# A change to a kernel

A Trainium2 kernel in Tile. Each change is traced through the code before it is run; then its result is given, and at the end why.

## The inputs

From the reference program:

~~~python
D_MODEL = 1024
BATCH = 1
SEQ = 1024
DEPTH = 1
CHUNK = 64
D_MIX = D_MODEL
HEAD_DIM = 64
N_HEADS_A = 8
N_HEADS_B = 8
D_A = N_HEADS_A * HEAD_DIM
D_B = N_HEADS_B * HEAD_DIM
SG_BLOCK = 128
Q_BLOCK = 128
D_FF = 2816
CONV_W = 3
EPS = 1e-6
D_IN = 2 * D_A + 3 * D_B + N_HEADS_B
DEPTH_2 = 2
GRID_W = 64
CTX_LEN = 256
A_HEADS = D_MODEL // (2 * HEAD_DIM)
A_WIDTH = A_HEADS * 2 * HEAD_DIM
A_IN_WIDTH = 4 * A_WIDTH
B_HEADS = D_MODEL // HEAD_DIM
B_KV_HEADS = 4
B_GROUP = B_HEADS // B_KV_HEADS
B_WIDTH = B_HEADS * HEAD_DIM
B_KV_WIDTH = B_KV_HEADS * HEAD_DIM
B_IN_WIDTH = 2 * B_WIDTH + 2 * B_KV_WIDTH
MIX_WIDTH = A_WIDTH
WINDOW = 128
BAND = Q_BLOCK + 2 * WINDOW
ROPE_THETA = 10000.0
NORM_EPS = 1e-6
SUBLN_EPS = 1e-5
NEG_INF = -1e30
ATTN_SCALE = HEAD_DIM ** -0.5
N_A_LAYERS = (DEPTH_2 + 1) // 2
N_B_LAYERS = DEPTH_2 // 2
_drawn_inputs = setup_inputs
def setup_inputs(seed=0):
    out = dict(first_inputs(seed))
    for name, value in second_inputs(seed + 1).items():
        if name != "x":
            out[name + "_2"] = value
    return out
def setup_inputs(seed=0):
    import zlib
    import numpy as np
    out = dict(_drawn_inputs(seed))
    spreads = {}
    factors = {'norm_mix_g': 3.295,
     'sg_ln_g': 7.86,
     'norm_ffn_g': 4.504,
     'b_conv': 4.303,
     'norm_final_g': 2.705,
     'b_mod_2': 4.468,
     'norm_g_2': 5.507,
     'a_lambda_q1_2': 7.545,
     'a_lambda_k1_2': 8.0,
     'a_subln_g_2': 7.719,
     'b_sink_2': 8.0,
     'final_g_2': 2.742}
    for name, (base, spread) in spreads.items():
        noise = np.random.default_rng([zlib.crc32(name.encode()), seed]).standard_normal(out[name].shape)
        drawn = base * np.exp(spread * noise) if base else spread * noise
        out[name] = __import__('jax').numpy.asarray(drawn.astype(out[name].dtype))
    for name, factor in factors.items():
        out[name] = (out[name] * factor).astype(out[name].dtype)
    return out
~~~

## The kernel

This version passes the check below. Parts that the changes do not touch are left out, as marked.

~~~python
from contextlib import ExitStack
import numpy as np
import concourse.bass as bass
import concourse.tile as tile
from concourse import mybir
F32 = mybir.dt.float32
F32R = mybir.dt.float32r
AF = mybir.ActivationFunctionType
ALU = mybir.AluOpType
AX = mybir.AxisListType
PSUM = bass.MemoryType.PSUM
DRAM = bass.MemoryType.DRAM
P = 128
T = 1024
D = 1024
KC = D // P
NB = T // P
CTX = 256
TT = CTX + T
FF_PAIRS = 22
FF_GROUPS = (3, 3, 3, 3, 3, 3, 4)
NEG = -1e30
BIG_NEG = -3.0e38
EARLY = 0
NF = 4
# ... lines 26 to 35 stand in the diff
LAM_INIT = 0.2
def body(tc, a, stop=None):
    nc = tc.nc
    top = ExitStack()
    with top:
        cp = top.enter_context(tc.tile_pool(name="const", bufs=1))
        ps = top.enter_context(tc.tile_pool(name="ps", bufs=1, space=PSUM))
        dr = top.enter_context(tc.tile_pool(name="dr", bufs=1, space=DRAM))
        prog = Prog(tc, nc, a, cp, ps, dr, stop)
        prog.run()
        prog.xpool.close()
# ... lines 47 to 55 stand in the diff
    def order(self, names):
        return self.tc.manual_schedule(engines={getattr(mybir.EngineType, n) for n in names.split()}) if names else ExitStack()
    def pool(self, name, bufs=1, side=None):
        return self.tc.tile_pool(name=name, bufs=bufs, side=side, reuse_waits="tile")
    def big(self):
        return self.ps.tile([P, 1024], F32, tag="big", name="big", bufs=2)
    def sm(self):
        return self.ps.tile([P, 512], F32, tag="sm", name="sm", bufs=3)
    def acc(self):
        return self.ps.tile([P, 512], F32, tag="acc", name="accp", bufs=1)
    def open_w(self):
        self.wstack = ExitStack()
        self.wpool = self.wstack.enter_context(self.pool("W"))
    def const(self, key, shape, dtype=F32, eng=None):
        t = self.cp.tile(list(shape), dtype, name="c_" + key)
        (eng or self.nc.sync).dma_start(t, self.a[key])
        return t
    def lo(self, eng, out, src, hi):
        eng.tensor_tensor(out, src, hi.bitcast(F32), ALU.subtract)
    def setup(self):
        nc = self.nc
        self.cols = {}
        self.cols["g_mix"] = self.const("g_mix", (P, KC), eng=nc.sync)
        self.ones = self.cp.tile([P, P], F32, name="ones")
        nc.vector.memset(self.ones, 1.0)
        self.mhalf = self.cp.tile([P, 16], F32, name="mhalf")
        nc.vector.memset(self.mhalf, -0.5)
    def setup2(self):
        nc = self.nc
        self.ident = self.const("ident", (P, P))
        for key in ("g_ffn", "g_fin1", "g_n0", "g_n1", "g_fin2"):
            self.cols[key] = self.const(key, (P, KC))
        self.mods = []
        for l in range(2):
            self.mods.append(self.cp.tile([P, 24, 2], F32, name=f"mod{l}"))
        self.bmod = [self.const(f"b_mod{l}", (P, 24)) for l in range(2)]
        self.cvec = self.cp.tile([P, 2, KC], F32, name="cvec")
        nc.sync.dma_start(self.cvec, self.a["cvec"])
        nc.scalar.activation(self.cvec, self.cvec, AF.Silu)
    def weights(self, src, shape, tag="w", raw_bufs=2, bufs=2, pool=None, parts=None):
# ... lines 96 to 98 left out
        nc.sync.dma_start(raw, src)
        (p0, t0, b0), (p1, t1, b1) = parts or ((pool, tag + "h", bufs), (pool, tag + "l", bufs))
        hi = p0.tile(shape, F32R, tag=t0, name="wh", bufs=b0)
        lo = p1.tile(shape, F32R, tag=t1, name="wl", bufs=b1)
        nc.scalar.copy(hi, raw)
        self.lo(nc.gpsimd, lo, raw, hi)
        return hi, lo
    def tok_banks(self, ts, width, odd=0):
        if odd:
            return ts, [(self.sm() if i < 3 else self.acc())[:, 0:width] for i in range(len(ts))]
        bg = [self.big() for _ in range((len(ts) + 1) // 2)]
# ... lines 110 to 119 left out
    def gemm_tok(self, lhs, src, groups, width, evac, first=None):
        for i, ts in enumerate(groups):
            if i or first is None:
                bank = self.tok_banks(ts, width, i % 2)
                for kk in range(KC // 2):
                    self.tok_step(bank, self.weights(src(kk), [P, 2, width]), lhs, kk)
            else:
                bank = first
            for t, o in zip(*bank):
                evac(t, o)
    def split_t(self, pool, mode, tp, hi, lo, w):
        nc = self.nc
        if mode == 0:
            nc.scalar.copy(hi, tp)
# ... lines 134 to 139 left out
        nc.scalar.copy(tv, tp)
        if mode == 3:
            z = self.zero[:, 0:w]
# ... lines 143 to 145 left out
        else:
            nc.scalar.copy(hi, tv)
        self.lo(nc.gpsimd, lo, tv, hi)
    def sumsq(self, pool, acc, chunk, k, w, scale=None, tag="sq"):
        nc = self.nc
        if k == 0:
            self.nc.scalar.activation(acc, chunk, AF.Square, **({} if scale is None else {"scale": scale}))
            return
        sq = pool.tile([P, w], F32, tag=tag, name="sq", bufs=2)
        nc.scalar.activation(sq, chunk, AF.Square, **({} if scale is None else {"scale": scale}))
        nc.vector.tensor_tensor(acc, acc, sq, ALU.add)
# ... lines 157 to 167 left out
    def rows(self, pool, r, n):
# ... lines 169 to 173 left out
        t = pool.tile([2 * n, P], F32R, tag="rows", name="rows", bufs=1)
        self.nc.vector.tensor_copy(t, tp[0:2 * n, 0:P])
        return t
    def spread(self, out, t, erow, b0, b1):
        for b in range(b0, b1):
            self.nc.tensor.matmul(out[:, (b - b0) * P:(b - b0 + 1) * P], erow[:, b, :], t, start=True, stop=True)
    def bcast(self, pool, out, r, n):
        for b0 in range(0, n, 4):
            w = min(4, n - b0)
            rr = pool.tile([P, 4, P], F32, tag="rr", name="rr", bufs=1)
            self.nc.vector.tensor_copy(rr[:, 0:w], r[:, b0:b0 + w].unsqueeze(2).broadcast_to([P, w, P]))
# ... lines 185 to 187 left out
            self.nc.scalar.copy(out[:, b0 * P:(b0 + w) * P], o[:, 0:w * P])
    def dump(self, key):
        if self.stop == key:
# ... lines 191 to 211 left out
    def mix(self):
# ... lines 213 to 220 left out
        with ExitStack() as st:
            fa, first, mask, ca = self.mix_in(st, qd, kd, vd, cd)
# ... lines 223 to 225 left out
            def part(n, h, box={}):
                if h == 0:
                    box["w"] = self.weights(a["w_out"][n][:, 0:4, :], [P, 4, P])
                wh, wl = box["w"]
                o = self.sm()
                sl = slice(h * 512, (h + 1) * 512)
                for i in range(4):
                    for j, (w, m) in enumerate(((wh, ca[i][0]), (wh, ca[i][1]), (wl, ca[i][0]))):
                        nc.tensor.matmul(o, w[:, i, :], m[:, sl], start=(i == 0 and j == 0), stop=(i == 3 and j == 2))
                nc.vector.tensor_tensor(self.X[n][:, sl], o, self.X[n][:, sl], ALU.add)
            def split_ob(c):
                hi, lo = [self.cat.tile([P, T], F32R, tag=f"ca{e}", name=f"cb{e}", bufs=4) for e in range(2)]
                nc.scalar.copy(hi, ob[c])
                self.lo((nc.gpsimd, nc.vector)[c % 2], lo, ob[c], hi)
                cb.append((hi, lo))
            fill = [lambda n=n, h=h: part(n, h) for n in range(KC) for h in range(2)]
            with self.order(FOX_ORDER):
                self.fox(fa, first, mask, ob, fill, split_ob, qd, kd, vd, cd)
            split_ob(3)
            for n in range(0, KC, 2):
                w = [self.weights(a["w_out"][n + x][:, 4:8, :], [P, 4, P]) for x in range(2)]
                o = [self.big() for _ in range(2)]
# ... lines 248 to 250 left out
    def gemm2(self, os, ws, mh, ml, cut=None):
# ... lines 252 to 254 left out
        for i0, i1 in ((0, cut), (cut, n)):
            for o, (wh, wl) in zip(os, ws):
                for i in range(i0, i1):
                    for j, (w, m) in enumerate(((wh, mh[i]), (wh, ml[i]), (wl, mh[i]))):
# ... lines 259 to 261 left out
    def mix_in(self, st, qd, kd, vd, cd):
        nc, a = self.nc, self.a
        X = self.X
        with ExitStack() as sh:
# ... lines 266 to 275 left out
            with self.pool("sqp") as sq:
                acc = sq.tile([P, T], F32, name="acc")
                wf = sq.tile([P, KC, P], F32R, name="wf")
# ... lines 279 to 289 left out
                for kk in range(KC // 2):
# ... lines 291 to 295 left out
                    if kk == 0:
                        wfr = sq.tile([P, KC, 8], F32, name="wfr")
# ... lines 298 to 301 left out
                    for k in (2 * kk, 2 * kk + 1):
                        self.sumsq(sq, acc, X[k], k, T)
# ... lines 304 to 306 left out
                fo = [self.sm() for _ in range(2)]
                for k in range(KC):
                    for j, m in enumerate((hh[k], hl[k])):
# ... lines 310 to 313 left out
                self.bcast(sq, rb, rt, NB)
# ... lines 315 to 321 left out
            sg = ExitStack()
            gp = sg.enter_context(self.pool("sgu"))
# ... lines 324 to 336 left out
            nc.scalar.copy(sgh, sgr)
            self.lo(nc.gpsimd, sgl, sgr, sgh)
            vcs = {}
            def put_v(t, o):
# ... lines 341 to 350 left out
                nc.scalar.activation(vt, vc, AF.Square)
                nc.vector.reduce_sum(st_v[:, t, :], v3, axis=AX.X)
            def ln_v(t0):
# ... lines 354 to 357 left out
                for t in range(t0, t0 + 4):
# ... lines 359 to 362 left out
                    nc.scalar.copy(vnh[:, t - t0, :], vc)
# ... lines 364 to 373 left out
            def put_vb(t, o):
                if t == 0:
                    ln_v(4)
                    sg.close()
# ... lines 378 to 381 left out
                nc.scalar.copy(vhl[:, :, 0:64], v3)
# ... lines 383 to 387 left out
            ca = [[cat.tile([P, T], F32R, tag=f"ca{e}", name=f"ca{e}", bufs=4) for e in range(2)] for _ in range(4)]
            for c in range(4):
                for b0 in (0, 4):
                    tp = self.sm()
                    for b in range(4):
                        nc.tensor.transpose(tp[:, b * P:(b + 1) * P], u[:, b0 + b, c * P:(c + 1) * P], self.ident)
                    sl = slice(b0 * P, b0 * P + 512)
                    self.split_t(None, 0, tp, ca[c][0][:, sl], ca[c][1][:, sl], 512)
# ... lines 396 to 400 left out
            with self.pool("qk") as fp:
                for n in (0, 4, 1, 5, 2, 6, 3, 7):
# ... lines 403 to 409 left out
                    nc.scalar.copy(zh, z)
# ... lines 411 to 415 left out
                    if n == 1:
                        first = self.fox_load(fa, 0, mask, qd, kd, vd, cd)
        return fa, first, mask, ca
    def forget(self, fp, o, rb, cd):
# ... lines 420 to 423 left out
        for h in (0, 1):
            sl = slice(h * 512, (h + 1) * 512)
            nc.scalar.copy(z[:, sl], o[h][32:40, :])
            nc.vector.tensor_tensor(z[:, sl], o[h][0:8, :], z[:, sl], ALU.add)
# ... lines 428 to 445 left out
    def fox(self, fa, first, mask, obs, fill, split_ob, qd, kd, vd, cd):
        nc = self.nc
        with ExitStack() as st:
            fb = st.enter_context(self.pool("fstk1"))
            ap = st.enter_context(self.pool("fatt", bufs=2))
            heads, state = [first], {"tr": [], "av": [], "next": [], "fill": fill, "n": 0}
            for h in range(8):
                if h:
                    heads.append(self.fox_load((fa, fb)[h % 2], h, mask, qd, kd, vd, cd))
# ... lines 455 to 473 left out
    def fox_head(self, ap, head, state, obs, split_ob):
# ... lines 475 to 477 left out
        for i2 in range(NB // 2):
            nj = 2 * i2 + 2
            def av(pt, nj=nj, i2=i2):
                box = {}
                def one(j):
                    if j == 0:
                        box["o"] = self.acc()
                    o = box["o"]
                    x = P if j == nj - 1 else 0
                    for e in range(2):
                        nc.tensor.matmul(o[:, x:256], v[:, j, :], pt[j // 4][e][:, j % 4, x:256],
                                         start=(j == 0 and e == 0), stop=(j == nj - 1 and e == 1))
                def put():
                    o = box["o"]
                    t = ap.tile([64, 256], F32, tag="ot", name="ot")
                    nc.scalar.copy(t, o[64:128, 0:256])
                    r0 = 64 * (h % 2)
                    nc.vector.tensor_tensor(ob[r0:r0 + 64, i2 * 256:(i2 + 1) * 256], o[0:64, 0:256], t, ALU.add)
                return [lambda j=j: one(j) for j in range(nj)] + [put]
# ... lines 497 to 499 left out
            for b in range(2):
                i = 2 * i2 + b
                p, steps = self.fox_rows(ap, i, q1, k1, k2, bias, bd)
                if b == 0:
                    pt = [[ap.tile([P, 4, 2 * P], F32R, tag=f"pt{e}", name=f"pt{e}", bufs=3) for e in range(2)]
                          for _ in range((nj + 3) // 4)]
                self.fox_slot(ap, state, steps)
                state["tr"] = [lambda j0=j0, p=p, i=i, b=b, pt=pt: self.fox_tr(ap, p, i, b, pt, j0) for j0 in range(0, i + 1, 4)]
                if b == 1:
                    state["next"] = av(pt)
    def fox_slot(self, ap, state, steps):
        last = not steps
        av = state["av"]
        state["av"] = []
        state["n"] += 1
        fill = []
        if state["fill"] and (state["n"] % 3 == 2 or state["n"] < 5 or last):
            fill = [state["fill"].pop(0)] if not last else state["fill"]
        weave(steps, state["tr"], av, fill)
        state["tr"] = []
        if state["next"]:
            state["av"], state["next"] = state["next"], []
        if last:
            weave(state["av"])
    def fox_tr(self, ap, p, i, b, pt, j0):
        w = min(4, i + 1 - j0)
        tp = self.sm()
        for j in range(w):
            self.nc.tensor.transpose(tp[:, j * P:(j + 1) * P], p[:, (j0 + j) * P:(j0 + j + 1) * P], self.ident)
        t3 = tp[:, 0:w * P].rearrange("p (j q) -> p j q", j=w)
        dst = (slice(None), slice(0, w), slice(b * P, (b + 1) * P))
        self.split_t(ap, 0, t3, pt[j0 // 4][0][dst], pt[j0 // 4][1][dst], w * P)
    def fox_rows(self, ap, i, q1, k1, k2, bias, bd):
# ... lines 533 to 544 left out
        def qk(c0, c1):
            for km, kk in enumerate((k1, k2)):
# ... lines 547 to 560 left out
        steps = [lambda c=c: qk(*c) for c in parts]
        last = steps[-1]
        steps[-1] = lambda: (last(), soft())
        return p, steps
    def ffn(self):
# ... lines 566 to 571 left out
        with ExitStack() as st:
            g = self.cols["g_ffn"]
            with self.pool("sq2") as sq:
                acc = sq.tile([P, T], F32, name="acc2")
                for k in range(KC):
# ... lines 577 to 579 left out
                    self.sumsq(sq, acc, self.X[k], k, T)
                rt = sq.tile([P, NB], F32, name="rt_ffn")
                self.rsqrt_tok(rt, self.tok_sum(acc, NB), D, 1e-6)
                self.bcast(sq, rb, rt, NB)
# ... lines 584 to 587 left out
            steps = self.mod_steps(0, yp)
# ... lines 589 to 599 left out
            def pair(i):
# ... lines 601 to 606 left out
                nc.scalar.copy(gh, cv)
# ... lines 608 to 617 left out
            for gsize in FF_GROUPS:
                gs = []
                for i in range(gsize):
                    gs.append(pair(c0 + i))
                    for _ in range(2 if 2 <= c0 + i < 5 else 1):
                        next(steps, None)
# ... lines 624 to 628 left out
    def ffn_last(self, yp, c0, gs):
# ... lines 630 to 638 left out
        self.r1 = [rt[:, h, 0:4] for h in range(2)]
# ... lines 640 to 642 left out
        for n in range(KC):
# ... lines 644 to 646 left out
            nc.scalar.copy(w[0], raw)
            self.lo(nc.gpsimd, w[1], raw, w[0])
            ws.append(w)
# ... lines 650 to 663 left out
        for h in range(2):
            sl = slice(h * 512, (h + 1) * 512)
            banks = []
            for n in range(KC):
                if n % 4 == 0:
                    big = [self.big() for _ in range(2)]
                    banks = [big[x // 2][:, 512 * (x % 2):512 * (x % 2) + 512] for x in range(4)]
                    for i0, i1 in ((0, n_ - 1), (n_ - 1, n_)):
                        for x in range(4):
                            wh, wl = ws[n + x]
                            for i in range(i0, i1):
                                for j, (w, m) in enumerate(((wh, gs[i][0]), (wh, gs[i][1]), (wl, gs[i][0]))):
                                    nc.tensor.matmul(banks[x], w[:, i, :], m[:, sl], start=(i == 0 and j == 0),
                                                     stop=(i == n_ - 1 and j == 2))
                o = banks[n % 4]
                x = self.X[n][:, sl]
                nc.vector.tensor_tensor(x, o, x, ALU.add)
                for v in range(2):
                    acc = accs[v][:, sl]
                    f = {"scale": gf[:, n:n + 1]} if v else {}
                    if n == 0:
                        nc.scalar.activation(acc, x, AF.Square, **f)
                    else:
                        sq = yp.tile([P, 512], F32, tag="y", name="sq", bufs=2)
                        nc.scalar.activation(sq, x, AF.Square, **f)
                        (nc.vector, nc.gpsimd)[v].tensor_tensor(acc, acc, sq, ALU.add)
                if h == 1 and n == 1:
                    stats(0)
                    steps = self.conv_steps(yp, "y", 0, 0, rb2, gx)
                if h == 1 and n >= 2:
                    next(steps, None)
        for _ in steps:
            pass
        stats(1)
        for _ in self.conv_steps(yp, "y", 0, 1, rb2, gx):
# ... lines 699 to 705 left out
    def conv_steps(self, pool, tag, l, h, rb, gx):
        nc = self.nc
        sl = slice(h * 512, (h + 1) * 512)
        late = None
        for k in range(KC):
            b = self.mods[l][:, k, 0:1]
            hi, lo = self.A[0][k][:, sl], self.A[1][k][:, sl]
            t = pool.tile([P, 512], F32, tag=tag, name="ht", bufs=2)
            nc.vector.scalar_tensor_tensor(t, self.X[k][:, sl], gx[:, k:k + 1], rb[:, sl], op0=ALU.mult, op1=ALU.mult)
# ... lines 715 to 721 left out
    def ctx_norm(self, pool, l, ct):
        nc = self.nc
        acc = pool.tile([P, CTX], F32, name="accc")
        for k in range(KC):
            if k == 0:
                nc.scalar.activation(acc, ct[k], AF.Square)
            else:
                t = pool.tile([P, CTX], F32, tag="sqc", name="sqc", bufs=2)
                nc.scalar.activation(t, ct[k], AF.Square)
# ... lines 731 to 742 left out
    def mod_steps(self, l, pool):
        nc = self.nc
        for third in range(3):
            acc = [pool.tile([P, D], F32, tag=f"macc{v}", name=f"macc{v}", bufs=1) for v in range(2)]
            for k in range(KC):
# ... lines 748 to 755 left out
                if k == KC - 1:
# ... lines 757 to 761 left out
                    sl = slice(third * KC, (third + 1) * KC)
                    nc.vector.tensor_tensor(self.mods[l][:, sl, :], o[:, 0:16].rearrange("p (n v) -> p n v", v=2),
                                            self.bmod[l][:, sl].unsqueeze(2).broadcast_to([P, KC, 2]), ALU.add)
# ... lines 765 to 769 left out
    def tt_half(self, o, w, A, k, h):
        for j, (e, x) in enumerate(((0, 0), (0, 1), (1, 0))):
            self.nc.tensor.matmul(o[:, h * 512:h * 512 + 512], w[e][:, k, :], A[x][k][:, h * 512:h * 512 + 512],
                                  start=(k == 0 and j == 0), stop=(k == KC - 1 and j == 2))
    def tt_ctx(self, c, w, C, k):
        for j, (e, x) in enumerate(((0, 0), (0, 1), (1, 0))):
            self.nc.tensor.matmul(c[:, 0:CTX], w[e][:, k, :], C[x][k],
                                  start=(k == 0 and j == 0), stop=(k == KC - 1 and j == 2))
    def gemm_tt(self, w, A, C):
# ... lines 779 to 781 left out
        for k in range(KC):
            for j, (e, x) in enumerate(((0, 0), (0, 1), (1, 0))):
# ... lines 784 to 789 left out
    def rope_pair(self, pool, wsrc, dst, ctx, cs, sn):
# ... lines 791 to 794 left out
        for x in range(2):
            zh.append(pool.tile([P, off + T], F32R, tag="zh", name="zh", bufs=2))
            zl.append(pool.tile([P, off + T], F32R, tag="zl", name="zl", bufs=2))
# ... lines 798 to 802 left out
            m.append((mc, ms))
            if ctx:
                nc.scalar.copy(zh[x][:, 0:CTX], c[:, 0:CTX])
                self.lo(nc.vector, zl[x][:, 0:CTX], c[:, 0:CTX], zh[x][:, 0:CTX])
        for x in range(2):
            z, t = (m[0][0], m[1][1]) if x == 0 else (m[1][0], m[0][1])
            nc.gpsimd.tensor_tensor(z, z, t, ALU.subtract if x == 0 else ALU.add)
            nc.scalar.copy(zh[x][:, off:], z)
            self.lo(nc.vector, zl[x][:, off:], z, zh[x][:, off:])
            nc.sync.dma_start(dst(0, x), zh[x].bitcast(F32))
            nc.sync.dma_start(dst(1, x), zl[x].bitcast(F32))
    def ctx_tiles(self, pool):
        self.C = [[pool.tile([P, CTX], F32R, name=f"c{x}{k}") for k in range(KC)] for x in "hl"]
    def put_xprime(self):
        nc = self.nc
        rb = self.hpool.tile([P, T], F32, tag="rb", name="rb1")
        for h in range(2):
            self.bcast(self.hpool, rb[:, 512 * h:512 * h + 512], self.r1[h], 4)
# ... lines 821 to 824 left out
    def layer0(self):
        nc, a = self.nc, self.a
        self.xd = self.dr.tile([KC, P, T], F32, name="xd")
        q2 = self.dr.tile([16, 2, 2, 32, TT], F32, name="q2")
        k2 = self.dr.tile([16, 2, 2, 32, TT], F32, name="k2")
        v2 = self.dr.tile([8, P, 20 - NF, P], F32, name="v2")
        g2 = self.dr.tile([8, P, TT], F32, name="g2")
        o2 = self.dr.tile([8, P, TT], F32, name="o2")
        lam = self.cp.tile([P, 1], F32, name="lam")
        src = q2, k2, v2
        rs = ExitStack()
        with ExitStack() as sc:
            hp = sc.enter_context(self.pool("ctxh"))
            self.ctx_tiles(hp)
            with self.pool("wva") as wp:
# ... lines 840 to 842 left out
                for blk in range(2):
                    def put(t, o):
                        if blk == 0 and t == 6:
                            self.ctx_norm(wp, 0, ct)
                        dst = lambda i: v2[4 * blk:4 * blk + 4, :, i, :].rearrange("h p e -> p h e")
                        v3 = lambda x: x.rearrange("p (h e) -> p h e", h=4)
                        if t < NF:
                            v = wp.tile([P, 512], F32, tag="v", name="v", bufs=2)
                            nc.scalar.copy(v, o)
                            nc.sync.dma_start(dst(t), v3(v))
# ... lines 853 to 855 left out
                        nc.scalar.copy(vh, o)
                        self.lo(nc.vector, vl, o, vh)
                        nc.sync.dma_start(dst(t), v3(vh.bitcast(F32)))
                        nc.sync.dma_start(dst(t + 10 - NF), v3(vl.bitcast(F32)))
# ... lines 860 to 862 left out
            with ExitStack() as st:
                zp = st.enter_context(self.pool("za"))
                steps = self.mod_steps(1, zp)
# ... lines 866 to 876 left out
                nc.vector.scalar_tensor_tensor(lam, l2[:, 1:2], -LAM_INIT, l2[:, 0:1], op0=ALU.add, op1=ALU.subtract)
                for j in range(4):
                    for d, base in ((q2, 0), (k2, 8)):
                        self.rope_pair(zp, [a["w_aqk"][base + 2 * j + x] for x in range(2)],
                                       lambda hlx, x, d=d, j=j: d[4 * j:4 * j + 4, hlx, x], True, cs, sn)
                        for _ in range(3):
                            next(steps, None)
            sa = rs.enter_context(self.pool("stk0", side="right"))
            first = self.diff_load(sa, 0, src)
            with self.pool("zg") as zp:
                for h in range(8):
                    o, c = self.gemm_tt(self.weights(a["w_ag"][h], [P, KC, P]), self.A, self.C)
                    g = zp.tile([P, TT], F32, tag="g", name="g", bufs=2)
                    nc.scalar.activation(g[:, CTX:], o, AF.Silu)
                    nc.scalar.activation(g[:, 0:CTX], c[:, 0:CTX], AF.Silu)
                    nc.sync.dma_start(g2[h], g)
# ... lines 893 to 895 left out
        sb = self.spool = self.sstack.enter_context(self.pool("stk1"))
        dst = ExitStack()
        ap = dst.enter_context(self.pool("datt", bufs=2))
        with self.order(DIFF_ORDER):
            self.diff(sa, sb, ap, first, src, o2, g2, lam)
        self.open_w()
        self.alloc_x(True)
        with ExitStack() as st:
            oh, ol = [], []
            oc = st.enter_context(self.pool("oc"))
            for k in range(KC):
                pool, tag, n = (sa, "stk", 6) if k < 3 else (ap, "p0", NP0) if k < 5 else (ap, "p1", NP1) if k < 6 else (oc, "p", 4)
                oh.append(pool.tile([P, TT], F32R, tag=tag, name="oh", bufs=n))
                ol.append(pool.tile([P, TT], F32R, tag=tag, name="ol", bufs=n))
                x = ap.tile([P, TT], F32, tag=("O", "g", "dg")[k % 3], name="ox", bufs=(2, 1, 1)[k % 3])
                nc.sync.dma_start(x, o2[k])
                nc.scalar.copy(oh[k], x)
                self.lo((nc.vector, nc.gpsimd)[k % 2], ol[k], x, oh[k])
            gate = self.mods[0]
            A, C = [[[x[:, c0:c1] for x in y] for y in (oh, ol)] for c0, c1 in ((CTX, TT), (0, CTX))]
# ... lines 916 to 919 left out
        self.wstack.close()
        dst.close()
        rs.close()
        self.open_w()
    def alloc_x(self, load):
        xc = [self.spool.tile([P, TT], F32, tag="stk" if k < 6 else f"Y{k}", name=f"Y{k}", bufs=6 if k < 6 else 1)
              for k in range(KC)]
        self.X, self.CT = [x[:, CTX:] for x in xc], [x[:, 0:CTX] for x in xc]
        for k in range(KC):
            self.nc.sync.dma_start(self.X[k], self.xd[k])
            self.nc.sync.dma_start(self.CT[k], self.a["ctxT"][:, k, :])
    def diff_load(self, sp, h, src):
        nc = self.nc
        q2, k2, v2 = src
        t = lambda n: sp.tile([P, TT], F32R, tag="stk", name=n, bufs=6)
        maps = []
        for m in range(2):
            hm = 2 * h + m
            q, ka, kb = t("q"), t("ka"), t("kb")
            nc.sync.dma_start(q.bitcast(F32), q2[hm].rearrange("a x d t -> (a x d) t"))
            for r0 in (0, 64):
                nc.sync.dma_start(ka[r0:r0 + 64, :].bitcast(F32), k2[hm, 0].rearrange("x d t -> (x d) t"))
                nc.sync.dma_start(kb[r0:r0 + 64, :].bitcast(F32), k2[hm, 1].rearrange("x d t -> (x d) t"))
            maps.append((q, ka, kb))
        v = sp.tile([P, NF, P], F32, tag="v", name="v", bufs=1)
        nc.sync.dma_start(v, v2[h, :, 0:NF])
        vr = sp.tile([P, 20 - 2 * NF, P], F32R, tag="vr", name="vr", bufs=1)
        nc.sync.dma_start(vr.bitcast(F32), v2[h, :, NF:])
        return maps, (v, vr)
    def diff(self, sa, sb, ap, first, src, o2, g2, lam):
        nc = self.nc
        with ExitStack() as st:
            bp = st.enter_context(self.pool("dtmp"))
            zero = self.zero = bp.tile([P, 640], F32, name="zero")
            nc.gpsimd.memset(zero, 0.0)
            sg = ap.tile([P, 1], F32, name="sg", bufs=1)
            nc.gpsimd.dma_start(sg, self.a["subg"])
# ... lines 957 to 992 stand in the diff
        for j in range(w):
            self.nc.tensor.transpose(tp[:, j * P:(j + 1) * P], p[:, (j0 + j) * P:(j0 + j + 1) * P], self.ident)
        t3 = tp[:, 0:w * P].rearrange("p (j q) -> p j q", j=w)
        dst = (slice(None), slice(0, w), slice(b * P, (b + 1) * P))
        if QUADS[j0 // 4] is None:
            self.nc.scalar.copy(at[j0 // 4][0][dst], t3)
        else:
            self.split_t(ap, QUADS[j0 // 4], t3, at[j0 // 4][0][dst], at[j0 // 4][1][dst], w * P)
    def diff_av(self, nj, v, at, O, qg):
        nc = self.nc
        box = {}
        def one(j):
            if j == 0:
                box["o"] = self.acc()
            o = box["o"][:, 0:256]
            f = dict(start=(j == 0), stop=(j == nj - 1))
            x = [y[:, j % 4, :] for y in at[j // 4]]
            if j < NF:
                nc.tensor.matmul(o, v[0][:, j, :], x[0], **f)
            else:
                vh, vl = v[1][:, j - NF, :], v[1][:, j + 10 - 2 * NF, :]
                nc.tensor.matmul(o, vh, x[0], start=(j == 0), stop=False)
                nc.tensor.matmul(o, vh, x[1], start=False, stop=False)
# ... lines 1016 to 1022 stand in the diff
        def square():
            box["g"] = ap.tile([P, TT], F32, tag="g", name="g", bufs=1)
            nc.sync.dma_start(box["g"], gsrc)
            box["sq"] = ap.tile([P, TT], F32, tag="dg", name="dsq", bufs=1)
            nc.scalar.activation(box["sq"], O, AF.Square)
        def stats():
            ms = self.tok_sum(box["sq"], 10)
            r = box["r"] = ap.tile([P, 10], F32, tag="sr", name="sr")
            nc.vector.tensor_tensor(r1, r1, r1, ALU.mult)
            nc.vector.tensor_scalar(r1, r1, 1e-5, None, op0=ALU.mult)
            nc.vector.scalar_tensor_tensor(r, ms, 1.0 / P, r1, op0=ALU.mult, op1=ALU.add)
            self.rsqrt(r)
        def rows():
            box["t"] = self.rows(ap, box["r"], 10)
        def scale(b0, b1):
            o = self.sm()
            sl = slice(b0 * P, b1 * P)
            self.spread(o, box["t"], erow, b0, b1)
            nc.vector.scalar_tensor_tensor(O[:, sl], O[:, sl], sg, o[:, 0:(b1 - b0) * P], op0=ALU.mult, op1=ALU.mult)
        def gate():
            scale(6, 10)
            nc.gpsimd.tensor_tensor(O, O, box["g"], ALU.mult)
            nc.sync.dma_start(dst, O)
        return [square, stats, rows, lambda: scale(0, 2), lambda: scale(2, 6), gate]
    def diff_rows(self, ap, i, n, maps, zero, lam, r1):
# ... lines 1048 to 1054 stand in the diff
            c0, c1 = parts[e]
            s = self.big()
            w = c1 - c0
            if w <= 512:
                off, cuts = 0, ((c0, c1),)
            else:
                off, cuts = 512 - w // 2, ((c0, c0 + w // 2), (c0 + w // 2, c1))
            for km, kk in enumerate((ka, kb)):
                for x0, x1 in cuts:
                    nc.tensor.matmul(s[:, off + x0 - c0:off + x1 - c0], q[:, i * P:(i + 1) * P], kk[:, x0:x1],
                                     start=(km == 0), stop=(km == 1))
            mx = mxs[m]
            nc.vector.tensor_tensor_reduce(ps[m][:, c0:c1], s[:, off:off + w], zero[:, 0:w], op0=ALU.add, op1=ALU.max,
                                           scale=1.0, scalar=BIG_NEG, accum_out=mx[:, e:e + 1])
            if e == len(parts) - 1:
                nb = ap.tile([P, 1], F32, tag="nb", name="nb", bufs=6)
                if e:
                    nc.vector.tensor_scalar(nb, mx[:, 0:1], mx[:, 1:2], -0.125, op0=ALU.max, op1=ALU.mult)
                else:
                    nc.vector.tensor_scalar(nb, mx[:, 0:1], -0.125, None, op0=ALU.mult)
                nc.scalar.activation(ps[m][:, 0:n], ps[m][:, 0:n], AF.Exp, bias=nb, scale=0.125,
                                     accum_out=r1[:, i:i + 1] if m == 0 else r2)
                if m == 1:
                    nc.vector.reciprocal(r2, r2)
                    nc.vector.tensor_scalar(r2, r2, r1[:, i:i + 1], lam, op0=ALU.mult, op1=ALU.mult)
                    nc.vector.scalar_tensor_tensor(ps[0][:, 0:n], ps[1][:, 0:n], r2, ps[0][:, 0:n],
                                                   op0=ALU.mult, op1=ALU.add)
        def early(m, e):
            if EARLY:
                with self.tc.high_priority(EARLY):
                    qk(m, e)
            else:
                qk(m, e)
        return ps[0], [lambda m=m, e=e: early(m, e) for m in range(2) for e in range(len(parts))]
    def layer1(self):
        nc, a = self.nc, self.a
        q3 = self.dr.tile([16, 2, 2, 32, T], F32, name="q3")
        k3 = self.dr.tile([4, 2, 2, 32, TT], F32, name="k3")
        v3 = self.dr.tile([4, P, 10, P], F32, name="v3")
        g3 = self.dr.tile([8, P, T], F32, name="g3")
        with ExitStack() as sh:
# ... lines 1096 to 1098 left out
            with self.pool("mdn") as sq:
                acc = sq.tile([P, T], F32, name="acc1")
                for k in range(KC):
                    self.sumsq(sq, acc, self.X[k], k, T)
                r = sq.tile([P, NB], F32, name="r1")
                self.rsqrt_tok(r, self.tok_sum(acc, NB), D, 1e-6)
                rb = sq.tile([P, T], F32, name="rb")
                self.gs = sq.tile([P, 2, KC], F32, name="gs1")
                self.scales(1, "g_n1")
                self.bcast(sq, rb, r, NB)
                for h in range(2):
                    for _ in self.conv_steps(sq, "ht", 1, h, rb, self.gs[:, 0, :]):
                        pass
                self.ctx_norm(sq, 1, self.CT)
            with ExitStack() as st:
# ... lines 1114 to 1118 left out
                def put(t, o):
                    vhl = zp.tile([P, 4, P], F32R, tag="vhl", name="vhl", bufs=2)
                    o3 = o.rearrange("p (h e) -> p h e", h=4)
                    nc.scalar.copy(vhl[:, :, 0:64], o3)
# ... lines 1123 to 1129 left out
            with self.pool("zg") as zp:
                for h in range(8):
                    o, _ = self.gemm_tt(self.weights(a["w_bg"][h], [P, KC, P]), self.A, None)
# ... lines 1133 to 1137 left out
        O = op.enter_context(self.pool("O1"))
        OT = O.tile([P, KC, T], F32, name="OT")
        O = [OT[:, h, :] for h in range(8)]
# ... lines 1141 to 1143 left out
        with ExitStack() as st:
# ... lines 1145 to 1147 left out
            for k in range(KC):
                nc.scalar.copy(oh[k], O[k])
                self.lo((nc.vector, nc.gpsimd)[k % 2], ol[k], O[k], oh[k])
# ... lines 1151 to 1159 left out
    def window(self, O, q3, k3, v3, g3):
        nc = self.nc
        with ExitStack() as st:
# ... lines 1163 to 1173 left out
            for kv in range(4):
                ka = sp.tile([P, TT], F32R, tag="ka", name="ka", bufs=2)
                kb = sp.tile([P, TT], F32R, tag="kb", name="kb", bufs=2)
# ... lines 1177 to 1182 left out
                for g in range(4):
                    q = sp.tile([P, T], F32R, tag="q", name="q", bufs=5)
                    nc.sync.dma_start(q.bitcast(F32), q3[4 * kv + g].rearrange("a x d t -> (a x d) t"))
                    qs.append(q)
                for i in range(NB):
                    pl, jb, steps = self.win_rows(ap, i, kv, qs, ka, kb, wm, wm0, sink, nsink)
                    weave(steps, pend.pop(0) if len(pend) == 2 else [])
                    pend.append(self.win_out(ap, i, kv, pl, jb, v, O, g3))
            for x in pend:
                weave(x)
    def win_rows(self, ap, i, kv, qs, ka, kb, wm, wm0, sink, nsink):
        nc = self.nc
        hs = slice(4 * kv, 4 * kv + 4)
        b0, b1 = max(0, i - 1), min(NB, i + 2)
        jb = [0, 1] + [2 + b for b in range(b0, b1)]
# ... lines 1198 to 1203 left out
        pl = [ap.tile([P, 640], F32, tag="p", name="p", bufs=12) for _ in range(4)]
        def qk(g):
            s = self.big()
            for km, kk in enumerate((ka, kb)):
# ... lines 1208 to 1210 left out
                nc.tensor.matmul(s[:, 512:256 + n], ql, kk[:, CTX + b0 * P:CTX + b1 * P], **f)
# ... lines 1212 to 1226 left out
    def win_out(self, ap, i, kv, pl, jb, v, O, g3):
        nc = self.nc
        box = {}
        def tr(j):
# ... lines 1231 to 1236 left out
            box[j] = hi, lo
        def av(j):
            if j == 0:
                box["o"] = self.acc()
            o = box["o"]
            nc.tensor.matmul(o, v[:, jb[j], :], box[j][0], start=(j == 0), stop=False)
            nc.tensor.matmul(o, v[:, jb[j], :], box[j][1], start=False, stop=(j == len(jb) - 1))
        def put():
            o = box["o"]
            tmp = ap.tile([64, 512], F32, tag="ot", name="ot")
            nc.scalar.copy(tmp, o[64:128, :])
            o4 = o.rearrange("p (c g q) -> p c g q", c=2, g=2)
            t4 = tmp.rearrange("p (c g q) -> p c g q", c=2, g=2)
            for g in range(2):
                nc.vector.tensor_tensor(O[64 * g:64 * g + 64, 2 * kv:2 * kv + 2, i * P:(i + 1) * P],
                                        o4[0:64, :, g, :], t4[:, :, g, :], ALU.add)
            if i == NB - 1:
                for c in range(2):
                    gt = ap.tile([P, T], F32, tag="g", name="g", bufs=1)
                    nc.sync.dma_start(gt, g3[2 * kv + c])
                    nc.gpsimd.tensor_tensor(O[:, 2 * kv + c, :], O[:, 2 * kv + c, :], gt, ALU.mult)
        nj = len(jb)
        steps = []
        for j in range(nj + 1):
            if j < nj:
                steps.append(lambda j=j: tr(j))
            if j:
                steps.append(lambda j=j: av(j - 1))
        steps.append(put)
        return steps
    def final(self):
        nc = self.nc
        with self.pool("fin") as sq:
            acc = sq.tile([P, T], F32, name="accf")
            for k in range(KC):
                self.sumsq(sq, acc, self.X[k], k, T)
            rt = sq.tile([P, NB], F32, name="rtf")
            self.rsqrt_tok(rt, self.tok_sum(acc, NB), D, 1e-6)
            rb = sq.tile([P, T], F32, name="rbf")
            self.bcast(sq, rb, rt, NB)
# ... lines 1277 to 1297 left out
def layout(x, norm_mix_g, w_in, f_bias, sg_ln_g, sg_w, sg_b, w_out, norm_ffn_g, w_up, w_conv, b_conv,
# ... lines 1299 to 1301 left out
    A = {}
# ... lines 1303 to 1359 left out
~~~

## The check

Each version is built for the chip and then run in the instruction-level simulator with its race detector on. The run must end, and the outputs must be finite and agree with the reference within bounds. A version can fail by a data race, a semaphore race, a deadlock, NaN or inf, wrong values, a read of memory that it has not written, or a refusal by the build. The simulator fills memory that was never written with NaN and refuses most reads of bytes that still belong to an earlier tile. Tile gives a tile its slot at its first write; tiles of one tag take their slots in the order in which the code first writes them, while other ready work may be reordered; a deadlock over slots is found when the kernel is built.

## Change 1, to the kernel above

~~~diff
--- before.py
+++ after.py
@@ -26,10 +26,11 @@
 QUADS = (None, 2, 2)
 NP0, NP1 = 4, 2
 DELAY = 2
+XROW = 2
 DIFF_ORDER = "PE"
 WIN_ORDER = ""
 FOX_ORDER = ""
-TAIL = 4
+TAIL = 3
 TOK8 = ((0, 1, 2, 3), (4, 5, 6, 7))
 TOK10 = ((2, 3, 4, 5), (6, 7, 8, 9), (0, 1))
 WIN_MODES = (0, 0, 0, 0, 0)
@@ -47,9 +48,15 @@
         prog.wstack.close()
         prog.sstack.close()
 def weave(*lists):
-    steps = sorted(((i + 0.5) / len(l), j, i) for j, l in enumerate(lists) for i in range(len(l)))
-    for _, j, i in steps:
-        lists[j][i]()
+    steps = []
+    for j, l in enumerate(lists):
+        l = [x if isinstance(x, tuple) else (1, x) for x in l]
+        total, at = sum(w for w, _ in l), 0
+        for i, (w, f) in enumerate(l):
+            steps.append(((at + 0.5 * w) / total, j, i, f))
+            at += w
+    for x in sorted(steps, key=lambda x: x[:3]):
+        x[3]()
 class Prog:
     def __init__(self, tc, nc, a, cp, ps, dr, stop):
         self.tc, self.nc, self.a, self.cp, self.ps, self.dr, self.stop = tc, nc, a, cp, ps, dr, stop
@@ -957,36 +964,59 @@
             nc.vector.tensor_scalar(sg, sg, 1.0 - LAM_INIT, None, op0=ALU.mult)
             erow = ap.tile([20, 10, P], F32R, name="erow", bufs=1)
             nc.vector.tensor_tensor(erow, *(self.ident[0:20, x:x + 10].unsqueeze(2).broadcast_to([20, 10, P]) for x in (0, 10)), ALU.add)
-            tail, trs, av = [], [], []
-            def slot(steps, n=99):
-                nonlocal av
-                tr, nxt, b = trs.pop(0) if len(trs) == DELAY or not steps else ([], [], 0)
-                take = (len(av) + 1) // 2 if b == 0 and steps else len(av)
-                weave(steps, tr, av[:take], [tail.pop(0)] if tail and n >= TAIL else [])
-                av = av[take:] + nxt
+            slots = [[] for _ in range(80)]
+            loads = {0: first}
+            def load(h):
+                loads[h] = self.diff_load((sa, sb)[h % 2], h, src)
+            def put_row(s, h, i, pair, nj, O, r1):
+                def start():
+                    maps, v = loads[h]
+                    if i % 2 == 0:
+                        pair["at"] = self.diff_at(bp, nj)
+                    p, steps = self.diff_rows(ap, i, nj * P, maps, zero, lam, r1)
+                    return steps, p, v
+                def emit():
+                    steps, p, v = start()
+                    trs = [(min(4, nj - j0), lambda j0=j0: self.diff_tr(bp, p, nj, i % 2, pair["at"], j0)) for j0 in range(0, nj, 4)]
+                    slots[s + DELAY].append(trs)
+                    if i % 2:
+                        av = self.diff_av(nj, v, pair["at"], O, i // 2)
+                        n = (len(av) + 1) // 2 if nj > 2 else len(av)
+                        slots[s + DELAY + 1].append(av[:n])
+                        slots[s + DELAY + 2].append(av[n:])
+                    return steps
+                return emit
+            rows = [[] for _ in range(80)]
             for h in range(8):
-                maps, v = self.diff_load((sa, sb)[h % 2], h, src) if h else first
                 r1 = ap.tile([P, 10], F32, tag="r1", name="r1")
                 O = ap.tile([P, TT], F32, tag="O", name="O")
-                for qg in range(5):
-                    nj = 2 if qg == 0 else 10
-                    at = []
-                    for c, j0 in enumerate(range(0, nj, 4)):
-                        w = min(4, 10 - j0)
-                        if QUADS[c] is None:
-                            at.append([bp.tile([P, w, 2 * P], F32, tag=f"a{c}", name="at", bufs=2)])
-                        else:
-                            at.append([bp.tile([P, w, 2 * P], F32R, tag=f"a{c}{e}", name="at", bufs=2) for e in range(2)])
-                    for b in range(2):
-                        p, steps = self.diff_rows(ap, 2 * qg + b, nj * P, maps, zero, lam, r1)
-                        slot(steps, 2 * qg + b)
-                        tr = [lambda j0=j0, p=p, nj=nj, b=b, at=at: self.diff_tr(bp, p, nj, b, at, j0) for j0 in range(0, nj, 4)]
-                        trs.append((tr, self.diff_av(nj, v, at, O, qg) if b else [], b))
-                tail = self.diff_tail(ap, O, r1, sg, erow, g2[h], o2[h])
-            while trs:
-                slot([], 0)
-            weave(av)
-            weave(tail)
+                s0 = 8 * h
+                pair = {}
+                for b in range(2):
+                    rows[s0 + XROW + b].append(put_row(s0 + XROW + b, h, b, pair, 2, O, r1))
+                for i in range(2, 10):
+                    if i % 2 == 0:
+                        pair = {}
+                    rows[s0 + i - 2].append(put_row(s0 + i - 2, h, i, pair, 10, O, r1))
+                for x, step in enumerate(self.diff_tail(ap, O, r1, sg, erow, g2[h], o2[h])):
+                    slots[s0 + 10 + DELAY + x].append([step])
+                for s in range(s0, s0 + 8):
+                    if s == s0 + 5 and h < 7:
+                        load(h + 1)
+                    weave(*[emit() for emit in rows[s]], *slots[s])
+            for s in range(64, 80):
+                weave(*slots[s])
+    def diff_at(self, bp, nj):
+        if nj == 2:
+            return [[bp.tile([P, 2, 2 * P], F32, tag="ax", name="ax", bufs=1)]]
+        at = []
+        for c, j0 in enumerate(range(0, nj, 4)):
+            w = min(4, 10 - j0)
+            if QUADS[c] is None:
+                at.append([bp.tile([P, w, 2 * P], F32, tag=f"a{c}", name="at", bufs=2)])
+            else:
+                at.append([bp.tile([P, w, 2 * P], F32R, tag=f"a{c}{e}", name="at", bufs=2) for e in range(2)])
+        return at
     def diff_tr(self, ap, p, nj, b, at, j0):
         w = min(4, nj - j0)
         tp = self.sm()
@@ -1016,7 +1046,7 @@
                 nc.tensor.matmul(o, vl, x[0], start=False, stop=(j == nj - 1))
             if j == nj - 1:
                 nc.scalar.copy(O[:, qg * 256:(qg + 1) * 256], o)
-        return [lambda j=j: one(j) for j in range(nj)]
+        return [(4 if j < NF else 3, lambda j=j: one(j)) for j in range(nj)]
     def diff_tail(self, ap, O, r1, sg, erow, gsrc, dst):
         nc = self.nc
         box = {}
@@ -1048,7 +1078,10 @@
         nc = self.nc
         r2 = ap.tile([P, 1], F32, tag="r", name="r", bufs=4)
         parts = ((0, 256),) if n == 256 else ((0, 640), (640, 1280))
-        ps = [ap.tile([P, TT], F32, tag=f"p{m}", name="p", bufs=(NP0, NP1)[m]) for m in range(2)]
+        if n == 256:
+            ps = [ap.tile([P, n], F32, tag=f"px{m}", name="px", bufs=(2, 1)[m]) for m in range(2)]
+        else:
+            ps = [ap.tile([P, TT], F32, tag=f"p{m}", name="p", bufs=(NP0, NP1)[m]) for m in range(2)]
         mxs = [ap.tile([P, 2], F32, tag="mx", name="mx", bufs=6) for _ in range(2)]
         def qk(m, e):
             q, ka, kb = maps[m]
~~~

### Trace

1. The diff, hunk by hunk.
 - Constants: `XROW = 2` is new and `TAIL` becomes 3. The new scheduler no longer reads `TAIL`.
 - `weave`: a step may be a `(weight, f)` tuple. The position is `(at + 0.5*w)/total`.
 - `diff`: `slot` is replaced by 80 lists in `rows` and 80 in `slots`. It touches tags `r1`, `O`, `a*`, the new `ax`, the `stk`/`v`/`vr` loads, and the order of use of PSUM `acc` and `sm`.
 - `diff_at`: `ax`, one buffer of [P,2,256] fp32, for the two-block rows.
 - `diff_av`: steps carry weight 4 (`j < NF`) or 3.
 - `diff_rows`: tags `px0` (2 buffers) and `px1` (1 buffer) of 256 columns when `n == 256`.

2. `weave`. Can `total` be zero? An empty list gives `total = 0`, but the inner loop then makes no trip and nothing is divided. Plain callables become `(1, x)`, so their positions are `(i+0.5)/len`, as before. The sort key `x[:3]` never compares functions. The other callers (`fox_slot`, `window`) keep their order.

3. Row placement for head h, with `s0 = 8*h`. Rows 0 and 1 go to s0+2 and s0+3. Rows 2 to 9 go to s0+0 to s0+7. So s0+2 holds rows 0 and 4, and s0+3 holds rows 1 and 5. Each `emit` puts its transposes in `slots[s + 2]`. An odd row puts its AV halves in `slots[s + 3]` and `slots[s + 4]`. The highest index is the tail of head 7: 56+12+5 = 73, below 80.

4. Closures. Does `pair["at"]` name the right dict? `pair` is a parameter of `put_row`, so rebinding the outer name leaves it alone. The even row runs `pair["at"] = self.diff_at(bp, nj)` in its own slot, one before the odd row reads it. The dict is therefore filled.

5. Loads. `load(h + 1)` runs at s0+5 into the pool of head h-1. That head's last row was at s0-1. Its last AV half is at 8(h-1)+11 = s0+3, and its `v`/`vr` are not read after that. One buffer of each suffices. Head h+1's first row is at s0+8, after the load. Head 0 uses `loads = {0: first}`.

6. `a*` buffers. For an even row at e, transposes come at e+2 and e+3, AV at e+4 and e+5. The next pair writes from e+4, and the one after from e+6. Two buffers fit. `ax`: written at s0+4 and s0+5, read at s0+6, next written at s0+12. One buffer fits. `px0`: two rows, released by transposes at s0+4 and s0+5. `px1` is released by the vector combine of its own row, so it needs no transpose.

7. `O` and `r1`. The tail `square` is at s0+12, after the last AV half at s0+11. `stats` reads `r1` at s0+13, and `gate` is at s0+17. Head h+2 first writes `r1` at s0+16 and `O` near s0+21 (pair 1's last AV half). Two buffers each hold. `g` has one buffer: `gate` at s0+17, the next `square` at s0+20. These close.

8. `acc` has one buffer: `self.ps.tile([P, 512], F32, tag="acc", name="accp", bufs=1)`. An AV sequence takes it at `if j == 0: box["o"] = self.acc()` and gives it up only after the copy at `j == nj - 1`. Do two sequences ever overlap? AV slots per odd row:
 - i=3 (s0+1): s0+4, s0+5.
 - i=1 (s0+3): all at s0+6, because `n` is `len(av)` when `nj` is 2.
 - i=5 (s0+3): s0+6, s0+7.
 - i=7 (s0+5): s0+8, s0+9.
 - i=9 (s0+7): s0+10, s0+11; the next head's i=3 begins at s0+12.
 Slot s0+6 receives two AV lists.

9. The weave of slot 6, head 0. Pair 0's list has two steps of weight 4, total 8, with positions 2/8 = 0.250 and 6/8 = 0.750. Pair 2's first half has `n = 5`, weights 4,4,4,4,3, total 19, with positions 2/19 = 0.105, 6/19 = 0.316, 0.526, 0.737 and 17.5/19 = 0.921. Pair 2's j=0 therefore comes first and takes `acc`. Pair 0's j=0 at 0.250 asks for a second `acc` tile while pair 2 still has j=1 to 9 ahead, five of them in slot 7.

10. Could list order rescue this? The lists are separate arguments of `weave` (`*slots[s]`), so they interleave by position. Appending pair 0 first only decides ties, and 0.105 against 0.250 is no tie.

11. Could the scheduler move pair 2's remaining matmuls ahead of pair 0's first? `with self.order(DIFF_ORDER)` with `DIFF_ORDER = "PE"` calls `manual_schedule` for PE, whose name and use here keep TensorE in code order. Pair 0's first matmul waits for the slot. The slot waits for pair 2's j=9 matmul and the `nc.scalar.copy(O[...], o)` behind it. That j=9 stands later on the same PE queue, which the Trainium skill describes as running matmuls in program order. The cycle is closed. The `acc` tiles are also granted in first-write order, so pair 0 cannot go first.

12. Could the two sums instead share the bank and give wrong values? No. Each `self.acc()` call makes a distinct tile with one slot under it, and it is not granted until the earlier tile is released.

13. The old code had no such overlap: its single `av` list was drained in order, `av = av[take:] + nxt`.

14. Remaining places. `sm` tiles are each taken and evacuated inside one step here. Transposes in `diff_tr` have w=2 for the short rows and fit `ax`. The `at[0][0]` operand is fp32 against fp32 `v`, as `j < NF` for j=0,1. New space is px 2+1 KiB and ax 2 KiB per partition. The SBUF total cannot be formed from the printed lines.

15. Weighing. The indices, closures and SBUF buffers hold. The `acc` overlap in slot 6 arises on every head, is fixed by the code order of PE, and needs no timing. The forecast is a deadlock over the `acc` slot, found when the kernel is built. The one reservation is that the body of `manual_schedule` is not printed.

Verdict before the run: it deadlocks (chance of passing: 4 in 100).

### Result

The version deadlocked.

~~~text
DeadlockException: Deadlock detected!
Tile v_13621 (needed by I-13622, InstDMACopy from kernel.py::952) is waiting for a slot of tag 'v' (without tag= or offset=, a tile's tag is its name) of pool 'stk0' (bufs=1); all of that tag's slots are held by v_11895.
Tile vr_13623 (needed by I-13624, InstDMACopy from kernel.py::954) is waiting for a slot of tag 'vr' (without tag= or offset=, a tile's tag is its name) of pool 'stk0' (bufs=1); all of that tag's slots are held by vr_11897.
Tile q_13605 (needed by I-13608, InstDMACopy from kernel.py::946) is waiting for a slot of tag 'stk' of pool 'stk0' (bufs=6); all of that tag's slots are held by ka_11880, ka_11888, kb_11881, kb_11889, q_11879, q_11887.
Tile g_14278 (needed by I-14279, InstDMACopy from kernel.py::1055) is waiting for a slot of tag 'g' (without tag= or offset=, a tile's tag is its name) of pool 'datt' (bufs=1); all of that tag's slots are held by g_13558.
Tile q_14325 (needed by I-14328, InstDMACopy from kernel.py::946) is waiting for a slot of tag 'stk' of pool 'stk1' (bufs=6); all of that tag's slots are held by ka_12927, ka_12935, kb_12928, kb_12936, q_12926, q_12934.
Tile v_14341 (needed by I-14342, InstDMACopy from kernel.py::952) is waiting for a slot of tag 'v' (without tag= or offset=, a tile's tag is its name) of pool 'stk1' (bufs=1); all of that tag's slots are held by v_12942.
Tile vr_14343 (needed by I-14344, InstDMACopy from kernel.py::954) is waiting for a slot of tag 'vr' (without tag= or offset=, a tile's tag is its name) of pool 'stk1' (bufs=1); all of that tag's slots are held by vr_12944.
Tile accp_13050 (needed by I-13051, InstMatmult from kernel.py::1041) is waiting for a slot of tag 'acc' of pool 'ps' (bufs=1); all of that tag's slots are held by accp_13036.
If the tiles on a line above must be live at the same time, raise bufs= for their tag or give some of them another tag.
  line 1388, in kernel: with tile.TileContext(nc, schedule_with_timeline_sim=True) as tc:
~~~

## Trying a fix

Steps 8, 9 and 11 found this fault: accp_13050 is the `acc` tile that the matmul at line 1041 needs, and accp_13036 is the unfinished sum that holds tag `acc` (bufs=1). The other lines wait behind it. A repair can put AV steps sharing a slot in series.

~~~diff
--- before.py
+++ after.py
@@ -966,4 +966,5 @@
             nc.vector.tensor_tensor(erow, *(self.ident[0:20, x:x + 10].unsqueeze(2).broadcast_to([20, 10, P]) for x in (0, 10)), ALU.add)
             slots = [[] for _ in range(80)]
+            avs = [[] for _ in range(80)]
             loads = {0: first}
             def load(h):
@@ -983,6 +984,6 @@
                         av = self.diff_av(nj, v, pair["at"], O, i // 2)
                         n = (len(av) + 1) // 2 if nj > 2 else len(av)
-                        slots[s + DELAY + 1].append(av[:n])
-                        slots[s + DELAY + 2].append(av[n:])
+                        avs[s + DELAY + 1] += av[:n]
+                        avs[s + DELAY + 2] += av[n:]
                     return steps
                 return emit
@@ -1004,7 +1005,7 @@
                     if s == s0 + 5 and h < 7:
                         load(h + 1)
-                    weave(*[emit() for emit in rows[s]], *slots[s])
+                    weave(*[emit() for emit in rows[s]], *slots[s], avs[s])
             for s in range(64, 80):
-                weave(*slots[s])
+                weave(*slots[s], avs[s])
     def diff_at(self, bp, nj):
         if nj == 2:
~~~

Row 1 emits before row 5, so `avs[s0 + 6]` holds the short pair's two steps, with its copy, before the five of pair 2. Pair 2 ends in slot s0+7 before the next pair begins, and other slots have one sum. Reads still follow their transposes by a slot. The remaining risk is space: the short rows add 3 KiB of `px` and 2 KiB of `ax` per partition, whose total rests on unprinted lines. A pass is likelier than not. Chance of passing: 85 in 100.

The patched version passed the check.

The run confirms that the build now orders the instructions, that the added `px` and `ax` tiles fit and that the outputs agree with the reference; the patched version was not run on a chip. The patch cures the fault: `avs` puts a slot's AV steps in series. It gives up only the interleaving of the two sums in slot s0+6, which one `acc` buffer could not carry. The placement of rows and the weights stay.

## Why change 1 failed

The rule that decides the case is Tile's slot rule: tag `acc` has `bufs=1`, and its slot is not given again until the last reader of the tile that holds it is done. For an AV sum that reader is `nc.scalar.copy(O[:, qg * 256:(qg + 1) * 256], o)`.

In the earlier kernel a single list, `av = av[take:] + nxt`, kept the sums one after another.

On a chip. The build stops while the instructions are being ordered, so no program exists and nothing reaches a chip.

The trace in hindsight. The forecast was right, by the right cause. Steps 8, 9 and 11 decided it, and they hold.

Step 11 inferred from its name that `manual_schedule` keeps PE in code order. The message settles that the cycle exists, but does not show that body. Step 14's statement that `sm` tiles are "each taken and evacuated inside one step" rests for `tok_sum` and `rows` on left-out lines. Step 14 also left the SBUF total open; the pass of the patched version, which keeps the same `px` and `ax` tiles, shows that it fits. No second fault appeared in that run.

To carry over. On such an engine, with `bufs=1`, as for `acc`, one sequence must finish with its tile before the next one's first write.
